# A change to a kernel

A Trainium2 kernel in Tile for eight cores. Each change is traced through the code before it is run; then its result is given, and at the end why.

## The inputs

From the reference program:

~~~python
D_MODEL = 2048
BATCH = 1
SEQ = 256
DEPTH = 2
CHUNK = 64
N_MIXERS = 2
N_LAYERS_A = (DEPTH + 1) // 2
N_LAYERS_B = DEPTH // 2
HEAD_DIM = 64
N_Q_HEADS = D_MODEL // HEAD_DIM
N_KV_HEADS = max(4, N_Q_HEADS // 8)
GQA_GROUP = N_Q_HEADS // N_KV_HEADS
WINDOW = 128
WIN_CHUNKS = WINDOW // CHUNK
QKV_WIDTH = (N_Q_HEADS + 2 * N_KV_HEADS) * HEAD_DIM
SGU_CHUNK = 128
SGU_WIDTH = D_MODEL
SGU_GROUPS = 16
SGU_GROUP_DIM = SGU_WIDTH // SGU_GROUPS
D_FF = -(-8 * D_MODEL // (3 * 256)) * 256
N_MOD = 6
EPS = 1e-6
NEG_INF = -1e30
kernel_name = "hybrid_swa_sink_gmlp_adaln_trunk"
_drawn_inputs = setup_float32
def setup_float32(seed: int = 0) -> dict:
    key = jax.random.key(0)
    ks = jax.random.split(key, 20)
    f32 = jnp.float32
    D = D_MODEL
    T = SGU_CHUNK
    nrm = lambda k, shape, s: jax.random.normal(k, shape, f32) * s
    return {
        "x": nrm(ks[0], (BATCH, SEQ, D), 1.0),
        "c": nrm(ks[1], (BATCH, D), 1.0),
        "w_ada": nrm(ks[2], (DEPTH, D, N_MOD * D), 0.5 * D ** -0.5),
        "b_ada": nrm(ks[3], (DEPTH, N_MOD * D), 0.02),
        "attn_w_qkv": nrm(ks[4], (N_LAYERS_A, D, QKV_WIDTH), D ** -0.5),
        "attn_q_gain": 1.0 + nrm(ks[5], (N_LAYERS_A, HEAD_DIM), 0.05),
        "attn_k_gain": 1.0 + nrm(ks[6], (N_LAYERS_A, HEAD_DIM), 0.05),
        "attn_sinks": nrm(ks[7], (N_LAYERS_A, N_Q_HEADS), 0.5),
        "attn_w_o": nrm(ks[8], (N_LAYERS_A, N_Q_HEADS * HEAD_DIM, D), (N_Q_HEADS * HEAD_DIM) ** -0.5),
        "sgu_w_in": nrm(ks[9], (N_LAYERS_B, D, 2 * SGU_WIDTH), D ** -0.5),
        "sgu_v_gain": 1.0 + nrm(ks[10], (N_LAYERS_B, SGU_WIDTH), 0.05),
        "sgu_w_s": nrm(ks[11], (N_LAYERS_B, SGU_GROUPS, T, T), T ** -0.5),
        "sgu_b_s": 1.0 + nrm(ks[12], (N_LAYERS_B, SGU_GROUPS, T), 0.05),
        "sgu_w_out": nrm(ks[13], (N_LAYERS_B, SGU_WIDTH, D), SGU_WIDTH ** -0.5),
        "ffn_w_gate": nrm(ks[14], (DEPTH, D, D_FF), D ** -0.5),
        "ffn_w_up": nrm(ks[15], (DEPTH, D, D_FF), D ** -0.5),
        "ffn_w_down": nrm(ks[16], (DEPTH, D_FF, D), D_FF ** -0.5),
    }
def setup_float32(seed=0):
    import zlib
    import numpy as np
    out = dict(_drawn_inputs(seed))
    spreads = {}
    factors = {'attn_q_gain': 8.0,
     'attn_k_gain': 8.0,
     'attn_sinks': 8.0,
     'sgu_v_gain': 6.197,
     'sgu_b_s': 5.385}
    for name, (base, spread) in spreads.items():
        noise = np.random.default_rng([zlib.crc32(name.encode()), seed]).standard_normal(out[name].shape)
        drawn = base * np.exp(spread * noise) if base else spread * noise
        out[name] = __import__('jax').numpy.asarray(drawn.astype(out[name].dtype))
    for name, factor in factors.items():
        out[name] = (out[name] * factor).astype(out[name].dtype)
    return out
def setup_inputs():
    return {k: jnp.asarray(v).astype(jnp.bfloat16) for k, v in setup_float32(0).items()}
~~~

## The kernel

This version passes the check below. Lines that stand in the diff are not repeated here, as marked.

~~~python
import numpy as np
from concourse import mybir, bass
from concourse.masks import make_identity
R8 = ("core_a", "core_b", "hbm")
G = [list(range(8))]
BF = mybir.dt.bfloat16
F32 = mybir.dt.float32
AF = mybir.ActivationFunctionType
OP = mybir.AluOpType
AX = mybir.AxisListType
EPS = 1e-6
# ... lines 12 to 17 stand in the diff
        "sgu_w_s": (None, R8, None, None),
        "sgu_b_s": (None, R8, None),
        "sgu_w_out": (None, None, R8),
        "ffn_w_gate": (None, None, R8),
        "ffn_w_up": (None, None, R8),
        "ffn_w_down": (None, R8, None),
    }
def _tables():
    p = np.arange(128)
    q = (p % 64)[:, None].astype(np.float64)
    c = np.arange(128)[None, :]
    d1 = np.abs(q + 64 - c)
    d2 = np.where(c < 64, np.abs(q - c), np.abs(q + 64 - (c - 64)))
    dist = np.concatenate([d1, d2], axis=1).astype(np.float32)
    cols = np.arange(16)[None, :]
    head = 4 * (cols // 2) + 2 * (cols % 2) + (p // 64)[:, None]
    slopes = (-(2.0 ** (-8.0 * (head + 1) / 32))).astype(np.float32)
    return dist, slopes
def kernel(tc, ins, outs):
    nc = tc.nc
    out = outs[0]
    x = ins["x"]
    dist_np, slopes_np = _tables()
    dist_d = nc.inline_tensor(dist_np, name="dist_tab")
    slope_d = nc.inline_tensor(slopes_np, name="slope_tab")
    pools = []
    def pool(*a, **k):
        cm = tc.tile_pool(*a, **k)
        p = cm.__enter__()
        pools.append(cm)
        return p
    cst = pool(name="cst", bufs=1)
    act = pool(name="act", bufs=1)
    wk = pool(name="wk", bufs=2)
    wts = pool(name="wts", bufs=1)
    ps = pool(name="ps", bufs=8, space=bass.MemoryType.PSUM)
# ... lines 54 to 59 stand in the diff
        d = nc.sync.dma_start(out=o, in_=i)
        last.append(d)
        K = 3
        if len(last) > K:
            tc.add_manual_dep(
                d.ins, last[-1 - K].ins.name,
                mybir.DependencyInfo(mybir.DependencyClass.Sync, mybir.DependencyReason.DATA),
# ... lines 67 to 119 stand in the diff
    nc.scalar.dma_start(out=dist[:], in_=dist_d[:, :])
# ... lines 121 to 179 stand in the diff
    nc.gpsimd.memset(blk[:], 0.0)
    nc.gpsimd.memset(blk[0:64, 0:64], 1.0 / 64)
    nc.gpsimd.memset(blk[64:128, 64:128], 1.0 / 64)
    onesf = cst.tile([128, 128], F32, name="onesf")
    nc.gpsimd.memset(onesf[:], 1.0)
    mhalf = cst.tile([128, 1], F32, name="mhalf")
    nc.gpsimd.memset(mhalf[:], -0.5)
    epsb = cst.tile([128, 1], F32, name="epsb")
# ... lines 188 to 193 stand in the diff
    nc.vector.tensor_copy(out=cT[:], in_=b0[:, 0:16])
    b1 = bank(BF, "ba_ps")
    nc.tensor.transpose(b1[:, 0:24], ba_rows[:], ident[0:24, 0:24])
    baT = cst.tile([128, 24], F32, name="baT")
    nc.vector.tensor_copy(out=baT[:], in_=b1[:, 0:24])
    mod = {}
    def ada(l, m, dst=None):
        w = wada[l, m]
        acc = bank(name="ada_ps")
        for t in range(2):
            for k in range(16):
                nc.tensor.matmul(acc[:, t:t + 1], lhsT=w[:, k, 128 * t:128 * t + 128], rhs=cT[:, k:k + 1], start=(k == 0), stop=(k == 15))
        if dst is None:
            o = cst.tile([128, 2], F32, name=f"mod{l}{m}")[:]
        else:
            o = dst
        i = 2 * (6 * l + m)
        if m in (1, 4):
            nc.vector.scalar_tensor_tensor(out=o, in0=acc[:, 0:2], scalar=1.0, in1=baT[:, i:i + 2], op0=OP.add, op1=OP.add)
# ... lines 213 to 254 stand in the diff
    nc.vector.tensor_copy(out=sink[:], in_=sink_b[:])
    kb = act.tile([128, 256], BF, name="kb")
    kmid = act.tile([128, 128], BF, name="kmid")
# ... lines 258 to 291 stand in the diff
        keys = {0: kb[:, 0:64], 1: kb[:, 0:128], 2: kmid[:, :], 3: kb[:, 128:256]}
        for t in range(2):
            for nl in range(2):
                n = 2 * h + nl
                i = 2 * t + nl
                kk = keys[n]
                w = kk.shape[1]
                for hh in range(2):
                    pr = slice(64 * hh, 64 * hh + 64)
                    nc.tensor.matmul(sp[pr, 128 * i:128 * i + w], lhsT=q[pr, t, 64 * nl:64 * nl + 64], rhs=kk[pr, :], start=True, stop=True)
        for t in range(2):
            for nl in range(2):
                n = 2 * h + nl
                i = 2 * t + nl
                w = 64 if n == 0 else 128
                d0 = 128 if n in (0, 2) else 0
                if n == 0:
                    nc.gpsimd.memset(sb[:, i, 64:128], NEG)
                nc.vector.scalar_tensor_tensor(out=sb[:, i, 0:w], in0=dist[:, d0:d0 + w], scalar=slope[:, t:t + 1], in1=sp[:, 128 * i:128 * i + w], op0=OP.mult, op1=OP.add)
        mx = wk.tile([128, 4], F32, name="mx")
        nc.vector.reduce_max(out=mx[:], in_=sb[:], axis=AX.X)
        nm = wk.tile([128, 4], F32, name="nm")
        es = wk.tile([128, 4], F32, name="es")
        sm = wk.tile([128, 4], F32, name="sm")
        for t in range(2):
            nc.vector.tensor_scalar(out=nm[:, 2 * t:2 * t + 2], in0=mx[:, 2 * t:2 * t + 2], scalar1=sink[:, t:t + 1], scalar2=-1.0, op0=OP.max, op1=OP.mult)
        p = sb
        for i in range(4):
            nc.scalar.activation(out=p[:, i, :], in_=sb[:, i, :], func=AF.Exp, bias=nm[:, i:i + 1], accum_out=sm[:, i:i + 1])
        for t in range(2):
            nc.scalar.activation(out=es[:, 2 * t:2 * t + 2], in_=nm[:, 2 * t:2 * t + 2], func=AF.Exp, bias=sink[:, t:t + 1])
        nc.vector.tensor_tensor(out=sm[:], in0=sm[:], in1=es[:], op=OP.add)
        rc = wk.tile([128, 4], F32, name="rc")
        nc.vector.reciprocal(out=rc[:], in_=sm[:])
# ... lines 326 to 331 stand in the diff
        pT = wk.tile([128, 4, 128], BF, name="pT", tag="h1k", bufs=4)
        nc.vector.tensor_copy(out=pT[:].rearrange("p i q -> p (i q)"), in_=pt[:, 0:512])
        oa = bank(name="o_ps")
        vals = {0: vb[:, 0, :], 1: vb[:, 0, :], 2: vmid[:, :], 3: vb[:, 1, :]}
        for t in range(2):
            for nl in range(2):
                i = 2 * t + nl
                for hh in range(2):
                    nc.tensor.matmul(oa[64 * hh:64 * hh + 64, 128 * t + 64 * nl:128 * t + 64 * nl + 64], lhsT=vals[2 * h + nl], rhs=pT[:, i, 64 * hh:64 * hh + 64], start=True, stop=True)
        om = wk.tile([128, 256], BF, name="om", tag="om")
        nc.scalar.copy(out=om[:], in_=oa[:, 0:256])
        return om
    def gather(mine, name, n=256):
        g = big8(name)
        with tc.collective(replica_groups=G, shared_outs=[g[:]], sems=1) as cc:
            inc = cc.remote_dma_broadcast_einops(g[:, :, 0:n], mine, remote_sem=cc.sems[0], repeat="R p f -> S p R f")
            cc.wait_inc(cc.sems[0], inc, acquire=[g[:]])
        return g
    shm = {}
    def proj_res(h, w, g, gate):
        acc = bank(name="proj_ps")
        for t in range(2):
            for k in range(16):
                nc.tensor.matmul(acc[:, 128 * t:128 * t + 128], lhsT=w[:, k, 128 * t:128 * t + 128], rhs=g[:, k // 2, 128 * (k % 2):128 * (k % 2) + 128], start=(k == 0), stop=(k == 15))
        for t in range(2):
            nc.vector.scalar_tensor_tensor(out=resT[:, h, t, :], in0=acc[:, 128 * t:128 * t + 128], scalar=gate[:, t:t + 1], in1=resT[:, h, t, :], op0=OP.mult, op1=OP.add)
    def send_x(h, l, m_sh, m_sc):
        mine = wk.tile([128, 2, 130], BF, name="xs")
        for t in range(2):
            nc.scalar.activation(out=mine[:, t, 0:128], in_=resT[:, h, t, :], func=AF.Identity, scale=mod[l, m_sc][:, t:t + 1], bias=0.0)
        nc.gpsimd.tensor_copy(out=mine[:, :, 128], in_=mod[l, m_sh])
        nc.gpsimd.memset(mine[:, :, 129], 0.0)
        sq = wk.tile([128, 2, 128], BF, name="sqx", tag="sqx")
        nc.vector.tensor_tensor(out=sq[:], in0=resT[:, h, :, :], in1=resT[:, h, :, :], op=OP.mult)
        sp = bank(name="ssx_ps")
        for t in range(2):
            nc.tensor.matmul(sp[:, 0:1], lhsT=sq[:, t, :], rhs=ones[:, 0:1], start=(t == 0), stop=(t == 1))
        s0 = wk.tile([128, 1], F32, name="s0")
        nc.vector.tensor_copy(out=s0[:], in_=sp[:, 0:1])
        g = big8("xg")
        sa = act.tile([128, 8], F32, tag="sva", bufs=4, name="sa")
        with tc.collective(replica_groups=G, shared_outs=[g[:], sa[:]], sems=2) as cc:
            i2 = cc.remote_dma_broadcast_einops(sa[:].unsqueeze(2), s0[:], remote_sem=cc.sems[1], repeat="R p f -> S p R f")
# ... lines 375 to 380 stand in the diff
        nc.gpsimd.tensor_tensor(out=rs[:], in0=rs[:], in1=mhalf[:], op=OP.pow)
        dg = wk.tile([128, 128], F32, name="dg")
        nc.vector.tensor_scalar(out=dg[:], in0=ident[:], scalar1=rs[:], scalar2=None, op0=OP.mult)
        tp = bank(name="rs_ps")
# ... lines 385 to 415 stand in the diff
        nc.vector.tensor_tensor(out=t1[:], in0=acc[:, 0:128], in1=rsb[:], op=OP.mult)
# ... lines 417 to 422 stand in the diff
            for j in range(4):
                f = 4 * q + j
                for k in range(6):
                    nc.tensor.matmul(acc[:, 128 * j:128 * j + 128], lhsT=d[:, k, 128 * f:128 * f + 128], rhs=at[:, k, :], start=(k == 0), stop=(k == 5))
# ... lines 427 to 463 stand in the diff
        nc.tensor.transpose(bk[:, 128 * g:128 * g + 128], ws_sb[:, g, :], ident[:])
    nc.vector.tensor_copy(out=wsT[:].rearrange("p g t -> p (g t)"), in_=bk[:, 0:256])
# ... lines 466 to 538 stand in the diff
        for t in range(2):
            nc.tensor.transpose(ft[:, 128 * t:128 * t + 128], fb[:, t, :], ident[:])
        fm = wk.tile([128, 256], BF, name="fm", tag="vs")
# ... lines 542 to 546 stand in the diff
~~~

## The check

Each version is built for the chip and then run in the instruction-level simulator with its race detector on. The run must end, and the outputs must be finite and agree with the reference within bounds. A version can fail by a data race, a semaphore race, a deadlock, NaN or inf, wrong values, a read of memory that it has not written, or a refusal by the build. The simulator fills memory that was never written with NaN and refuses most reads of bytes that still belong to an earlier tile. Tile gives a tile its slot at its first write; tiles of one tag take their slots in the order in which the code first writes them, while other ready work may be reordered; a deadlock over slots is found when the kernel is built.

## Change 1, to the kernel above

~~~diff
--- before.py
+++ after.py
@@ -12,6 +12,7 @@
 NEG = -1e30
 def input_shard_spec():
     return {
+        "x": (None, None, R8),
         "attn_sinks": (None, R8),
         "attn_w_o": (None, None, R8),
         "sgu_v_gain": (None, R8),
@@ -54,6 +55,15 @@
     def bank(dtype=F32, name="bank"):
         n = 512 if dtype == F32 else 1024
         return ps.tile([128, n], dtype, tag="bank", name=name)
+    ctx = tc.manual_schedule(engines={mybir.EngineType.SP, mybir.EngineType.PE, mybir.EngineType.Activation})
+    ctx.__enter__()
+    c_sb = cst.tile([16, 128], BF, name="c_sb")
+    nc.scalar.dma_start(out=c_sb[:], in_=ins["c"][0, :].rearrange("(k p) -> k p", p=128))
+    xo = cst.tile([128, 2, 256], BF, name="xo")
+    nc.sync.dma_start(out=xo[:], in_=x[0, :, :].rearrange("(h p) f -> p h f", p=128))
+    nc.scalar.preload_act_table_set("silu_and_others")
+    ident = cst.tile([128, 128], BF, name="ident")
+    make_identity(nc, ident[:])
     pid = nc.sync.partition_id()
     last = []
     def wdma(o, i):
@@ -67,53 +77,41 @@
                 reason="bounded load backlog",
             )
         return d
-    c_sb = cst.tile([16, 128], BF, name="c_sb")
-    nc.scalar.dma_start(out=c_sb[:], in_=ins["c"][0, :].rearrange("(k p) -> k p", p=128))
-    ident = cst.tile([128, 128], BF, name="ident")
-    make_identity(nc, ident[:])
     def w8(name):
-        return wts.tile([128, 16, 256], BF, tag="w8", bufs=5, name=name)
+        return wts.tile([128, 16, 256], BF, tag="w8", bufs=6, name=name)
     def big(name):
-        return act.tile([128, 16, 130], BF, tag="big", bufs=6, name=name)
+        return act.tile([128, 16, 128], BF, tag="big", bufs=2, name=name)
     def big8(name):
-        return act.tile([128, 8, 260], BF, tag="big", bufs=6, name=name)
+        return act.tile([128, 8, 260], BF, tag="gat", bufs=4, name=name)
+    def load_half(t, c0, n, src, parts=2):
+        kk = 16 // parts
+        for q in range(parts):
+            wdma(t[:, kk * q:kk * q + kk, c0:c0 + n], src[128 * kk * q:128 * kk * (q + 1), :].rearrange("(k p) f -> p k f", p=128))
     wada = {}
     def load_ada(l, m):
         t = w8(f"ada{l}{m}")
-        for hf in range(2):
-            wdma(
-                t[:, 8 * hf:8 * hf + 8, :],
-                ins["w_ada"][l, 1024 * hf:1024 * hf + 1024, bass.ds(pid * 256 + m * 2048, 256)].rearrange("(k p) f -> p k f", p=128),
-            )
+        load_half(t, 0, 256, ins["w_ada"][l, :, bass.ds(pid * 256 + m * 2048, 256)])
         wada[l, m] = t
     ba_rows = cst.tile([24, 128], BF, name="ba_rows")
+    load_ada(0, 1)
     for l in range(2):
         nc.sync.dma_start(
             out=ba_rows[12 * l:12 * l + 12, :],
             in_=ins["b_ada"][l, :].rearrange("(m r f) -> r m f", m=6, r=8)[bass.ds(pid, 1)].rearrange("o m (t p) -> (o m) t p", p=128),
         )
-    load_ada(0, 1)
-    xr = []
-    for h in range(2):
-        t = big(f"xr{h}")[:].rearrange("p a b -> p (a b)")[:, 0:2048]
-        wdma(t, x[0, 128 * h:128 * h + 128, :])
-        xr.append(t)
     load_ada(0, 0)
     wq = w8("wq")
     wkv = w8("wkv")
     wq_src = ins["attn_w_qkv"][0]
-    for hf in range(2):
-        rows = slice(1024 * hf, 1024 * hf + 1024)
-        ks = slice(8 * hf, 8 * hf + 8)
-        wdma(wq[:, ks, :], wq_src[rows, bass.ds(pid * 256, 256)].rearrange("(k p) f -> p k f", p=128))
+    load_half(wq, 0, 256, wq_src[:, bass.ds(pid * 256, 256)])
     kvh = pid // 2
     for cdst, base in ((0, 2048), (64, 2048), (128, 2304)):
-        wdma(wkv[:, :, cdst:cdst + 64], wq_src[:, bass.ds(kvh * 64 + base, 64)].rearrange("(k p) f -> p k f", p=128))
+        load_half(wkv, cdst, 64, wq_src[:, bass.ds(kvh * 64 + base, 64)], 1)
     wo = w8("wo")
-    for hf in range(2):
-        wdma(wo[:, 8 * hf:8 * hf + 8, :], ins["attn_w_o"][0, 1024 * hf:1024 * hf + 1024, :].rearrange("(k p) f -> p k f", p=128))
-    xo = cst.tile([128, 2, 256], BF, name="xo")
-    nc.sync.dma_start(out=xo[:], in_=x[0, :, bass.ds(pid * 256, 256)].rearrange("(h p) f -> p h f", p=128))
+    load_half(wo, 0, 256, ins["attn_w_o"][0, :, :])
+    load_ada(0, 2)
+    load_ada(0, 4)
+    load_ada(0, 3)
     slope = cst.tile([128, 2], F32, name="slope")
     nc.sync.dma_start(out=slope[:], in_=slope_d[:, bass.ds(pid * 2, 2)])
     dist = cst.tile([128, 256], F32, name="dist")
@@ -121,59 +119,57 @@
     sink_b = cst.tile([128, 2], BF, name="sink_b")
     gains_b = cst.tile([128, 2], BF, name="gains_b")
     for hh in range(2):
-        nc.scalar.dma_start(
+        nc.gpsimd.dma_start(
             out=sink_b[64 * hh:64 * hh + 64, :],
             in_=ins["attn_sinks"][0:1, :].rearrange("o (t hh) -> o hh t", hh=2)[:, hh, :].to_broadcast([64, 2]),
         )
-        nc.scalar.dma_start(out=gains_b[64 * hh:64 * hh + 64, 0:1], in_=ins["attn_q_gain"][0, :].rearrange("(d o) -> d o", o=1))
-        nc.scalar.dma_start(out=gains_b[64 * hh:64 * hh + 64, 1:2], in_=ins["attn_k_gain"][0, :].rearrange("(d o) -> d o", o=1))
+        nc.gpsimd.dma_start(out=gains_b[64 * hh:64 * hh + 64, 0:1], in_=ins["attn_q_gain"][0, :].rearrange("(d o) -> d o", o=1))
+        nc.gpsimd.dma_start(out=gains_b[64 * hh:64 * hh + 64, 1:2], in_=ins["attn_k_gain"][0, :].rearrange("(d o) -> d o", o=1))
     vg_b = cst.tile([128, 2], BF, name="vg_b")
-    nc.scalar.dma_start(out=vg_b[:], in_=ins["sgu_v_gain"][0, :].rearrange("(t p) -> p t", p=128))
+    nc.gpsimd.dma_start(out=vg_b[:], in_=ins["sgu_v_gain"][0, :].rearrange("(t p) -> p t", p=128))
     bs_b = cst.tile([128, 2, 128], BF, name="bs_b")
-    nc.scalar.dma_start(out=bs_b[:], in_=ins["sgu_b_s"][0:1, :, :].to_broadcast([128, 2, 128]))
+    nc.gpsimd.dma_start(out=bs_b[:], in_=ins["sgu_b_s"][0:1, :, :].to_broadcast([128, 2, 128]))
     ws_sb = cst.tile([128, 2, 128], BF, name="ws_sb")
-    nc.scalar.dma_start(out=ws_sb[:], in_=ins["sgu_w_s"][0, :, :, :].rearrange("g t s -> t g s"))
-    load_ada(0, 2)
-    load_ada(0, 4)
-    load_ada(0, 3)
-    def load_ffn(l):
-        a = wts.tile([128, 16, 768], BF, tag="ffn", bufs=3, name=f"fa{l}")
-        b = wts.tile([128, 16, 768], BF, tag="ffn", bufs=3, name=f"fb{l}")
-        d = wts.tile([128, 6, 2048], BF, tag="wd", bufs=1, name=f"wd{l}")
-        g_s, u_s, d_s = ins["ffn_w_gate"][l], ins["ffn_w_up"][l], ins["ffn_w_down"][l]
-        def cols(dst, off, src, lo, n, parts):
-            kk = 16 // parts
-            for q in range(parts):
-                wdma(dst[:, kk * q:kk * q + kk, off:off + n],
-                     src[128 * kk * q:128 * kk * (q + 1), lo:lo + n].rearrange("(k p) f -> p k f", p=128))
-        cols(a, 0, g_s, 0, 384, 4)
-        cols(a, 384, u_s, 0, 384, 4)
-        cols(b, 0, g_s, 384, 320, 4)
-        cols(b, 320, u_s, 640, 64, 1)
-        cols(b, 384, u_s, 384, 256, 2)
-        nc.gpsimd.memset(d[0:64, 5, :], 0.0)
-        for k in range(5):
-            wdma(d[:, k, :], d_s[128 * k:128 * k + 128, :])
-        wdma(d[64:128, 5, :], d_s[640:704, :])
-        return a, b, d
-    ffn0 = load_ffn(0)
+    nc.gpsimd.dma_start(out=ws_sb[:], in_=ins["sgu_w_s"][0, :, :, :].rearrange("g t s -> t g s"))
+    wd = wts.tile([128, 6, 2048], BF, name="wd")
+    nc.gpsimd.memset(wd[0:64, 5, :], 0.0)
+    ats = []
+    for h in range(2):
+        at = act.tile([128, 6, 128], BF, name=f"ffact{h}")
+        nc.gpsimd.memset(at[0:64, 5, :], 0.0)
+        ats.append(at)
+    ffw = {}
+    def load_a(l):
+        a = wts.tile([128, 16, 768], BF, tag="fa", bufs=2, name=f"fa{l}")
+        b = wts.tile([128, 16, 640], BF, tag="fb", bufs=1, name=f"fb{l}")
+        load_half(a, 0, 448, ins["ffn_w_gate"][l, :, 0:448], 4)
+        load_half(b, 0, 384, ins["ffn_w_up"][l, :, 0:384], 4)
+        ffw[l] = (a, b)
+    def load_bd(l):
+        a, b = ffw[l]
+        load_half(b, 384, 256, ins["ffn_w_gate"][l, :, 448:704], 2)
+        load_half(a, 448, 320, ins["ffn_w_up"][l, :, 384:704], 4)
+        d_s = ins["ffn_w_down"][l]
+        for k, lo in enumerate((0, 128, 256, 448, 576)):
+            wdma(wd[:, k, :], d_s[lo:lo + 128, :])
+        wdma(wd[64:128, 5, :], d_s[384:448, :])
+    load_a(0)
+    load_bd(0)
     load_ada(0, 5)
     load_ada(1, 1)
     load_ada(1, 0)
     wsg = {}
     for part, base in ((1, 2048), (0, 0)):
         wsg[part] = w8(f"wsg{part}")
-        for hf in range(2):
-            wdma(wsg[part][:, 8 * hf:8 * hf + 8, :],
-                 ins["sgu_w_in"][0, 1024 * hf:1024 * hf + 1024, bass.ds(pid * 256 + base, 256)].rearrange("(k p) f -> p k f", p=128))
+        load_half(wsg[part], 0, 256, ins["sgu_w_in"][0, :, bass.ds(pid * 256 + base, 256)])
     load_ada(1, 2)
     wout = w8("wout")
-    for hf in range(2):
-        wdma(wout[:, 8 * hf:8 * hf + 8, :], ins["sgu_w_out"][0, 1024 * hf:1024 * hf + 1024, :].rearrange("(k p) f -> p k f", p=128))
+    load_half(wout, 0, 256, ins["sgu_w_out"][0, :, :])
     load_ada(1, 4)
     load_ada(1, 3)
+    load_a(1)
     load_ada(1, 5)
-    ffn1 = load_ffn(1)
+    load_bd(1)
     ones = cst.tile([128, 128], BF, name="ones")
     nc.gpsimd.memset(ones[:], 1.0)
     blk = cst.tile([128, 128], BF, name="blk")
@@ -188,6 +184,7 @@
     nc.gpsimd.memset(epsb[:], EPS)
     c_act = cst.tile([16, 128], BF, name="c_act")
     nc.scalar.activation(out=c_act[:], in_=c_sb[:], func=AF.Silu)
+    nc.scalar.preload_act_table_set("natural_log_exp_and_others")
     b0 = bank(BF, "cT_ps")
     nc.tensor.transpose(b0[:, 0:16], c_act[:], ident[0:16, 0:16])
     cT = cst.tile([128, 16], BF, name="cT")
@@ -213,42 +210,12 @@
         else:
             nc.vector.tensor_tensor(out=o, in0=acc[:, 0:2], in1=baT[:, i:i + 2], op=OP.add)
         mod[l, m] = o
-    mod_mine = cst.tile([128, 4], F32, name="mod_mine")
-    mod_all = cst.tile([128, 8, 4], F32, name="mod_all")
-    ada(0, 1, mod_mine[:, 0:2])
-    ada(0, 0, mod_mine[:, 2:4])
-    with tc.collective(replica_groups=G, shared_outs=[mod_all[:]], sems=1) as cc:
-        inc = cc.remote_dma_broadcast_einops(mod_all[:], mod_mine[:], remote_sem=cc.sems[0], repeat="R p f -> S p R f")
-        cc.wait_inc(cc.sems[0], inc, acquire=[mod_all[:]])
-    xnT = [big(f"xnT{h}") for h in range(2)]
-    h1T = [big(f"h1T{h}") for h in range(2)]
-    for h in range(2):
-        ss = wk.tile([128, 1], F32, name="ss")
-        nc.scalar.activation(out=h1T[h][:].rearrange("p a b -> p (a b)")[:, 0:2048], in_=xr[h], func=AF.Square, accum_out=ss[:])
-        rs = wk.tile([128, 1], F32, name="rs")
-        nc.vector.tensor_scalar(out=rs[:], in0=ss[:], scalar1=1.0 / 2048, scalar2=EPS, op0=OP.mult, op1=OP.add)
-        nc.gpsimd.tensor_tensor(out=rs[:], in0=rs[:], in1=mhalf[:], op=OP.pow)
-        nc.vector.tensor_scalar(out=xr[h], in0=xr[h], scalar1=rs[:], scalar2=None, op0=OP.mult)
-        for g in range(2):
-            bk = bank(BF, "xt_ps")
-            for j in range(8):
-                nc.tensor.transpose(bk[:, 128 * j:128 * j + 128], xr[h][:, 128 * (8 * g + j):128 * (8 * g + j) + 128], ident[:])
-            eng = nc.vector.tensor_copy if g else nc.scalar.copy
-            eng(out=xnT[h][:, 8 * g:8 * g + 8, 0:128], in_=bk[:].rearrange("p (k r) -> p k r", r=128))
     resT = act.tile([128, 2, 2, 128], F32, name="resT")
     bk = bank(BF, "xo_ps")
     for h in range(2):
         for t in range(2):
             nc.tensor.transpose(bk[:, (2 * h + t) * 128:(2 * h + t) * 128 + 128], xo[:, h, 128 * t:128 * t + 128], ident[:])
     nc.vector.tensor_copy(out=resT[:].rearrange("p h t r -> p (h t r)"), in_=bk[:, 0:512])
-    for k in range(16):
-        sc = mod_all[:, k // 2, k % 2:k % 2 + 1]
-        sh = mod_all[:, k // 2, 2 + k % 2:3 + k % 2]
-        for h in range(2):
-            if (k + h) % 2 == 0:
-                nc.vector.tensor_scalar(out=h1T[h][:, k, 0:128], in0=xnT[h][:, k, 0:128], scalar1=sc, scalar2=sh, op0=OP.mult, op1=OP.add)
-            else:
-                nc.scalar.activation(out=h1T[h][:, k, 0:128], in_=xnT[h][:, k, 0:128], func=AF.Identity, scale=sc, bias=sh)
     gk = cst.tile([128, 1], F32, name="gk")
     nc.vector.scalar_tensor_tensor(out=gk[:], in0=gains_b[:, 0:1], scalar=0.125, in1=gains_b[:, 1:2], op0=OP.mult, op1=OP.mult)
     sink = cst.tile([128, 2], F32, name="sink")
@@ -258,34 +225,66 @@
     vb = act.tile([128, 2, 64], BF, name="vb")
     vmid = act.tile([128, 64], BF, name="vmid")
     qn = [None, None]
-    def qkv(h):
+    shq = cst.tile([128, 4], F32, name="shq")
+    shv = cst.tile([128, 64], F32, name="shv")
+    qacc = [None, None]
+    vacc = [None, None]
+    def qkv_mm(h, j):
+        g = xg[h][0]
+        n = 129 if h == 0 else 128
+        if j == 0:
+            qacc[h] = bank(name="qkv_ps")
+        if j < 3:
+            w = wq[:, :, 128 * j:128 * j + 128] if j < 2 else wkv[:, :, 0:128]
+            for k in range(16):
+                nc.tensor.matmul(qacc[h][:, 132 * j:132 * j + n], lhsT=w[:, k, :], rhs=xk(g, k, n), start=(k == 0), stop=(k == 15))
+            return
+        vacc[h] = bank(name="v_ps")
+        for k in range(16):
+            nc.tensor.matmul(vacc[h][:, 0:64], lhsT=xk(g, k, 128), rhs=wkv[:, k, 128:192], start=(k == 0), stop=(k == 15))
+        if h == 0:
+            for k in range(16):
+                nc.tensor.matmul(vacc[h][:, 64:128], lhsT=g[:, k // 2, 130 * (k % 2) + 128:130 * (k % 2) + 129].to_broadcast([128, 128]), rhs=wkv[:, k, 128:192], start=(k == 0), stop=(k == 15))
+    def qk_norm(h):
+        rsb, rsx = xg[h][1], xg[h][2]
         r = slice(128 * h, 128 * h + 128)
-        acc = bank(name="qkv_ps")
+        a3 = qacc[h][:, 0:396].rearrange("p (j c) -> p j c", j=3)
+        if h == 0:
+            nc.vector.tensor_copy(out=shq[:, 0:3], in_=a3[:, :, 128])
+            nc.vector.tensor_tensor(out=shq[:, 3:4], in0=shq[:, 2:3], in1=gk[:], op=OP.mult)
+        tq = wk.tile([128, 3, 128], F32, name="tq")
+        nc.vector.tensor_tensor(out=tq[:], in0=a3[:, :, 0:128], in1=rsb[:].unsqueeze(1).to_broadcast([128, 3, 128]), op=OP.mult)
+        sq = wk.tile([128, 3, 128], BF, name="sq")
         for j in range(3):
-            for k in range(16):
-                nc.tensor.matmul(acc[:, 128 * j:128 * j + 128], lhsT=(wq[:, k, 128 * j:128 * j + 128] if j < 2 else wkv[:, k, 0:128]), rhs=h1T[h][:, k, 0:128], start=(k == 0), stop=(k == 15))
-        va = bank(name="v_ps")
-        for k in range(16):
-            nc.tensor.matmul(va[:, 0:64], lhsT=h1T[h][:, k, 0:128], rhs=wkv[:, k, 128:192], start=(k == 0), stop=(k == 15))
-        sq = wk.tile([128, 384], BF, name="sq")
-        nc.scalar.activation(out=sq[:], in_=acc[:, 0:384], func=AF.Square)
+            nc.scalar.activation(out=sq[:, j, :], in_=tq[:, j, :], func=AF.Square, bias=shq[:, j:j + 1])
+        kg = wk.tile([128, 128], F32, name="kg")
+        nc.vector.tensor_scalar(out=kg[:], in0=tq[:, 2, :], scalar1=gk[:], scalar2=shq[:, 3:4], op0=OP.mult, op1=OP.add)
         sp = bank(name="sqs_ps")
-        nc.tensor.matmul(sp[:, 0:384], lhsT=blk[:], rhs=sq[:], start=True, stop=True)
-        rr = wk.tile([128, 384], F32, name="rr", bufs=1)
-        nc.scalar.activation(out=rr[:], in_=sp[:, 0:384], func=AF.Ln, bias=epsb[:])
-        nc.scalar.activation(out=rr[:], in_=rr[:], func=AF.Exp, scale=-0.5)
+        nc.tensor.matmul(sp[:, 0:384], lhsT=blk[:], rhs=sq[:].rearrange("p j r -> p (j r)"), start=True, stop=True)
+        rr = wk.tile([128, 3, 128], F32, name="rr", bufs=1)
+        rf = rr[:].rearrange("p j r -> p (j r)")
+        nc.scalar.activation(out=rf, in_=sp[:, 0:384], func=AF.Ln, bias=epsb[:])
+        nc.scalar.activation(out=rf, in_=rf, func=AF.Exp, scale=-0.5)
         q = wk.tile([128, 2, 128], BF, name="qn")
-        nc.vector.tensor_tensor(out=q[:].rearrange("p t r -> p (t r)"), in0=acc[:, 0:256], in1=rr[:, 0:256], op=OP.mult)
-        nc.vector.scalar_tensor_tensor(out=kb[:, r], in0=acc[:, 256:384], scalar=gk[:], in1=rr[:, 256:384], op0=OP.mult, op1=OP.mult)
-        nc.scalar.copy(out=vb[:, h, :], in_=va[:, 0:64])
+        for j in range(2):
+            nc.vector.scalar_tensor_tensor(out=q[:, j, :], in0=tq[:, j, :], scalar=shq[:, j:j + 1], in1=rr[:, j, :], op0=OP.add, op1=OP.mult)
+        nc.vector.tensor_tensor(out=kb[:, r], in0=kg[:], in1=rr[:, 2, :], op=OP.mult)
+        qn[h] = q
         if h == 0:
             nc.gpsimd.tensor_copy(out=kmid[:, 64:128], in_=kb[:, 64:128])
+        else:
+            nc.gpsimd.tensor_copy(out=kmid[:, 0:64], in_=kb[:, 128:192])
+    def v_evac(h):
+        rsx = xg[h][2]
+        if h == 0:
+            nc.vector.tensor_copy(out=shv[:], in_=vacc[h][:, 64:128])
+        nc.vector.scalar_tensor_tensor(out=vb[:, h, :], in0=vacc[h][:, 0:64], scalar=rsx[:], in1=shv[:], op0=OP.mult, op1=OP.add)
+        if h == 0:
             nc.gpsimd.tensor_copy(out=vmid[64:128, :], in_=vb[64:128, 0, :])
         else:
-            nc.gpsimd.tensor_copy(out=kmid[:, 0:64], in_=kb[:, 128:192])
             nc.gpsimd.tensor_copy(out=vmid[0:64, :], in_=vb[0:64, 1, :])
-        qn[h] = q
-    def attn(h):
+    pns = [None, None]
+    def attn_s(h):
         q = qn[h]
         sp = bank(name="s_ps")
         sb = wk.tile([128, 4, 128], F32, name="sb")
@@ -326,6 +325,9 @@
         pn = wk.tile([128, 4, 128], BF, name="pn", tag="h1k", bufs=4)
         for i in range(4):
             nc.vector.tensor_scalar(out=pn[:, i, :], in0=p[:, i, :], scalar1=rc[:, i:i + 1], scalar2=None, op0=OP.mult)
+        pns[h] = pn
+    def attn_v(h):
+        pn = pns[h]
         pt = bank(BF, "pt_ps")
         for i in range(4):
             nc.tensor.transpose(pt[:, 128 * i:128 * i + 128], pn[:, i, :], ident[:])
@@ -375,6 +377,8 @@
             i1 = cc.remote_dma_broadcast_einops(g[:], mine[:].rearrange("p t r -> p (t r)"), remote_sem=cc.sems[0], repeat="R p f -> S p R f")
             cc.wait_inc(cc.sems[1], i2, acquire=[sa[:]])
             cc.wait_inc(cc.sems[0], i1, acquire=[g[:]])
+        return g, sa
+    def recv_x(g, sa):
         rs = wk.tile([128, 1], F32, name="rsx")
         nc.vector.reduce_sum(out=rs[:], in_=sa[:], axis=AX.X)
         nc.vector.tensor_scalar(out=rs[:], in0=rs[:], scalar1=1.0 / 2048, scalar2=EPS, op0=OP.mult, op1=OP.add)
@@ -385,31 +389,34 @@
         nc.tensor.matmul(tp[:, 0:128], lhsT=onesf[:], rhs=dg[:], start=True, stop=True)
         rsb = wk.tile([128, 128], F32, name="rsb")
         nc.scalar.copy(out=rsb[:], in_=tp[:, 0:128])
-        return g, rsb
+        return g, rsb, rs
     def xk(g, k, n):
         return g[:, k // 2, 130 * (k % 2):130 * (k % 2) + n]
-    def ffn(h, l, g, rsb, shw, wts3):
-        a, b, d = wts3
+    def silu_pair(h, j, acc, g, rsb, shw):
+        at = ats[h]
+        v = acc[:].rearrange("p (i c) -> p i c", i=2)
+        if h == 0:
+            nc.vector.tensor_copy(out=shw[:, 2 * j:2 * j + 2], in_=v[:, :, 128])
+        t1 = wk.tile([128, 2, 128], F32, name="t1", tag="t1")
+        nc.vector.tensor_tensor(out=t1[:], in0=v[:, :, 0:128], in1=rsb[:].unsqueeze(1).to_broadcast([128, 2, 128]), op=OP.mult)
+        s = wk.tile([128, 128], F32, name="sil", tag="sil", bufs=4)
+        nc.scalar.activation(out=s[:], in_=t1[:, 0, :], func=AF.Silu, bias=shw[:, 2 * j:2 * j + 1])
+        nc.vector.scalar_tensor_tensor(out=at[:, j, :], in0=t1[:, 1, :], scalar=shw[:, 2 * j + 1:2 * j + 2], in1=s[:], op0=OP.add, op1=OP.mult)
+    def ffn_gu(h, l, j, shw):
+        g, rsb = xg[h][0], xg[h][1]
         n = 129 if h == 0 else 128
-        at = act.tile([128, 6, 128], BF, tag="ffact", bufs=2, name="ffact")
-        nc.gpsimd.memset(at[0:64, 5, :], 0.0)
-        pairs = [(a, 0, 384), (a, 128, 512), (a, 256, 640), (b, 0, 384), (b, 128, 512)]
-        for j, (w, og, ou) in enumerate(pairs):
-            acc = bank(name="gu_ps")
-            for i, o in enumerate((og, ou)):
+        acc = bank(name="gu_ps")
+        a, b = ffw[l]
+        if j < 5:
+            pair = ((a, 128 * j), (b, 128 * j)) if j < 3 else ((b, 384 + 128 * (j - 3)), (a, 512 + 128 * (j - 3)))
+            for i, (w, o) in enumerate(pair):
                 for k in range(16):
                     nc.tensor.matmul(acc[:, 256 * i:256 * i + n], lhsT=w[:, k, o:o + 128], rhs=xk(g, k, n), start=(k == 0), stop=(k == 15))
-            v = acc[:].rearrange("p (i c) -> p i c", i=2)
-            if h == 0:
-                nc.vector.tensor_copy(out=shw[:, 2 * j:2 * j + 2], in_=v[:, :, 128])
-            t1 = wk.tile([128, 2, 128], F32, name="t1", tag="t1")
-            nc.vector.tensor_tensor(out=t1[:], in0=v[:, :, 0:128], in1=rsb[:].unsqueeze(1).to_broadcast([128, 2, 128]), op=OP.mult)
-            s = wk.tile([128, 128], F32, name="sil", tag="sil", bufs=4)
-            nc.scalar.activation(out=s[:], in_=t1[:, 0, :], func=AF.Silu, bias=shw[:, 2 * j:2 * j + 1])
-            nc.vector.scalar_tensor_tensor(out=at[:, j, :], in0=t1[:, 1, :], scalar=shw[:, 2 * j + 1:2 * j + 2], in1=s[:], op0=OP.add, op1=OP.mult)
-        acc = bank(name="gu_ps")
+            silu_pair(h, j, acc, g, rsb, shw)
+            return
+        at = ats[h]
         for k in range(16):
-            nc.tensor.matmul(acc[:, 0:n], lhsT=b[:, k, 256:384], rhs=xk(g, k, n), start=(k == 0), stop=(k == 15))
+            nc.tensor.matmul(acc[:, 0:n], lhsT=a[:, k, 384:512], rhs=xk(g, k, n), start=(k == 0), stop=(k == 15))
         if h == 0:
             nc.vector.tensor_copy(out=shw[:, 10:11], in_=acc[:, 128:129])
         t1 = wk.tile([128, 128], F32, name="t1b", tag="sil", bufs=4)
@@ -417,6 +424,8 @@
         s = wk.tile([128, 128], F32, name="silb", tag="sil", bufs=4)
         nc.scalar.activation(out=s[64:128, :], in_=t1[0:64, :], func=AF.Silu, bias=shw[0:64, 10:11])
         nc.vector.scalar_tensor_tensor(out=at[64:128, 5, :], in0=t1[64:128, :], scalar=shw[64:128, 10:11], in1=s[64:128, :], op0=OP.add, op1=OP.mult)
+    def ffn_down(h):
+        d, at = wd, ats[h]
         dp = big("dp")
         for q in range(4):
             acc = bank(name="dn_ps")
@@ -427,37 +436,124 @@
             eng = nc.vector.tensor_copy if q % 2 else nc.scalar.copy
             eng(out=dp[:, 4 * q:4 * q + 4, 0:128], in_=acc[:].rearrange("p (j r) -> p j r", r=128))
         return dp
-    def reduce_res(h, dp, gate):
+    def send_red(dp):
         rv = big8("rv")
         with tc.collective(replica_groups=G, shared_outs=[rv[:]], sems=1) as cc:
-            inc = cc.remote_dma_broadcast_einops(rv[:, :, 0:256].rearrange("p s (t r) -> p s t r", t=2), dp[:, :, 0:128].rearrange("p (s t) r -> p s t r", s=8), remote_sem=cc.sems[0], rearrange="R p S t f -> S p R t f")
+            inc = cc.remote_dma_broadcast_einops(rv[:, :, 0:256].rearrange("p s (t r) -> p s t r", t=2), dp[:, :, :].rearrange("p (s t) r -> p s t r", s=8), remote_sem=cc.sems[0], rearrange="R p S t f -> S p R t f")
             cc.wait_inc(cc.sems[0], inc, acquire=[rv[:]])
+        return rv
+    def recv_red(h, rv, gate):
         acc = bank(name="red_ps")
         for r in range(8):
             nc.tensor.matmul(acc[:, 0:256], lhsT=ident[:], rhs=rv[:, r, 0:256], start=(r == 0), stop=(r == 7))
         for t in range(2):
             nc.vector.scalar_tensor_tensor(out=resT[:, h, t, :], in0=acc[:, 128 * t:128 * t + 128], scalar=gate[:, t:t + 1], in1=resT[:, h, t, :], op0=OP.mult, op1=OP.add)
-    qkv(0)
-    om0 = attn(0)
-    og0 = gather(om0[:], "og")
-    qkv(1)
-    om1 = attn(1)
-    og1 = gather(om1[:], "og")
+    shz = cst.tile([128, 4], F32, name="shz")
+    zz = [{}, {}]
+    sgv = [None, None]
+    def sgu_z(h, part):
+        g, rsb = xg[h][0], xg[h][1]
+        n = 129 if h == 0 else 128
+        acc = bank(name="z_ps")
+        for t in range(2):
+            for k in range(16):
+                nc.tensor.matmul(acc[:, 256 * t:256 * t + n], lhsT=wsg[part][:, k, 128 * t:128 * t + 128], rhs=xk(g, k, n), start=(k == 0), stop=(k == 15))
+        v = acc[:].rearrange("p (i c) -> p i c", i=2)
+        if h == 0:
+            nc.vector.tensor_copy(out=shz[:, 2 * part:2 * part + 2], in_=v[:, :, 128])
+        t1 = wk.tile([128, 2, 128], F32, name="zt", tag="t1")
+        nc.vector.tensor_tensor(out=t1[:], in0=v[:, :, 0:128], in1=rsb[:].unsqueeze(1).to_broadcast([128, 2, 128]), op=OP.mult)
+        z = wk.tile([128, 2, 128], BF, name=f"z{part}", tag="h1k", bufs=4)
+        for t in range(2):
+            nc.scalar.activation(out=z[:, t, :], in_=t1[:, t, :], func=AF.Gelu, bias=shz[:, 2 * part + t:2 * part + t + 1])
+        zz[h][part] = z
+    def sgu_v(h):
+        z = zz[h][1]
+        sq = wk.tile([128, 2, 128], BF, name="sqv", tag="sqx")
+        nc.vector.tensor_tensor(out=sq[:], in0=z[:], in1=z[:], op=OP.mult)
+        sp = bank(name="ssv_ps")
+        for t in range(2):
+            nc.tensor.matmul(sp[:, 0:1], lhsT=sq[:, t, :], rhs=ones[:, 0:1], start=(t == 0), stop=(t == 1))
+        s0 = wk.tile([128, 1], F32, name="sv0")
+        nc.vector.tensor_copy(out=s0[:], in_=sp[:, 0:1])
+        sva = act.tile([128, 8], F32, tag="sva", bufs=4, name="sva")
+        with tc.collective(replica_groups=G, shared_outs=[sva[:]], sems=1) as cc:
+            inc = cc.remote_dma_broadcast_einops(sva[:].unsqueeze(2), s0[:], remote_sem=cc.sems[0], repeat="R p f -> S p R f")
+            cc.wait_inc(cc.sems[0], inc, acquire=[sva[:]])
+        vt = bank(BF, "vt_ps")
+        for t in range(2):
+            nc.tensor.transpose(vt[:, 128 * t:128 * t + 128], z[:, t, :], ident[:])
+        sgv[h] = (sva, vt)
+    def sgu_mix(h):
+        sva, vt = sgv[h]
+        rv = wk.tile([128, 1], F32, name="rv1")
+        nc.vector.reduce_sum(out=rv[:], in_=sva[:], axis=AX.X)
+        nc.vector.tensor_scalar(out=rv[:], in0=rv[:], scalar1=1.0 / 2048, scalar2=EPS, op0=OP.mult, op1=OP.add)
+        nc.gpsimd.tensor_tensor(out=rv[:], in0=rv[:], in1=mhalf[:], op=OP.pow)
+        vs = wk.tile([128, 256], BF, name="vs", tag="vs")
+        nc.vector.tensor_scalar(out=vs[:], in0=vt[:, 0:256], scalar1=rv[:], scalar2=None, op0=OP.mult)
+        sv = bank(name="sv_ps")
+        ym = wk.tile([128, 256], BF, name="ym", tag="om")
+        for t in range(2):
+            nc.tensor.matmul(sv[:, 128 * t:128 * t + 128], lhsT=vs[:, 128 * t:128 * t + 128], rhs=wsT[:, t, :], start=True, stop=True)
+        for t in range(2):
+            yt = wk.tile([128, 128], F32, name="yt", tag="sil", bufs=4)
+            nc.vector.scalar_tensor_tensor(out=yt[:], in0=sv[:, 128 * t:128 * t + 128], scalar=vg[:, t:t + 1], in1=bs_b[:, t, :], op0=OP.mult, op1=OP.add)
+            nc.vector.tensor_tensor(out=ym[:, 128 * t:128 * t + 128], in0=yt[:], in1=zz[h][0][:, t, :], op=OP.mult)
+        return ym
+    xg = [None, None]
+    dps = [None, None]
+    og = [None, None]
+    def send(h, l, a, b):
+        xg[h] = send_x(h, l, a, b)
+    def recv(h):
+        xg[h] = recv_x(*xg[h])
+    ada(0, 1)
+    ada(0, 0)
+    send(0, 0, 0, 1)
+    send(1, 0, 0, 1)
+    recv(0)
+    for j in range(4):
+        qkv_mm(0, j)
+    recv(1)
+    qkv_mm(1, 0)
+    qk_norm(0)
+    v_evac(0)
+    qkv_mm(1, 1)
+    attn_s(0)
+    qkv_mm(1, 2)
+    qkv_mm(1, 3)
+    qk_norm(1)
+    v_evac(1)
+    og[0] = gather(attn_v(0)[:], "og")
+    attn_s(1)
     ada(0, 2)
     ada(0, 4)
     ada(0, 3)
+    proj_res(0, wo, og[0], mod[0, 2])
+    send(0, 0, 3, 4)
+    og[1] = gather(attn_v(1)[:], "og")
+    nc.scalar.preload_act_table_set("silu_and_others")
+    proj_res(1, wo, og[1], mod[0, 2])
+    send(1, 0, 3, 4)
     shw0 = cst.tile([128, 11], F32, name="shw0")
     shw1 = cst.tile([128, 11], F32, name="shw1")
-    xg = [None, None]
-    for h, og in enumerate((og0, og1)):
-        proj_res(h, wo, og, mod[0, 2])
-        xg[h] = send_x(h, 0, 3, 4)
-    dps = []
-    for h in range(2):
-        dps.append(ffn(h, 0, *xg[h], shw0, ffn0))
+    recv(0)
+    for j in range(6):
+        ffn_gu(0, 0, j, shw0)
+    recv(1)
+    dps[0] = send_red(ffn_down(0))
+    for j in range(3):
+        ffn_gu(1, 0, j, shw0)
     ada(0, 5)
     ada(1, 1)
     ada(1, 0)
+    recv_red(0, dps[0], mod[0, 5])
+    for j in range(3, 6):
+        ffn_gu(1, 0, j, shw0)
+    send(0, 1, 0, 1)
+    nc.scalar.preload_act_table_set("gelu_and_others")
+    dps[1] = send_red(ffn_down(1))
     wsT = cst.tile([128, 2, 128], BF, name="wsT")
     bk = bank(BF, "ws_ps")
     for g in range(2):
@@ -466,73 +562,38 @@
     nc.gpsimd.memset(wsT[64:128, :, 0:64], 0.0)
     vg = cst.tile([128, 2], F32, name="vg")
     nc.vector.tensor_copy(out=vg[:], in_=vg_b[:])
-    for h in range(2):
-        reduce_res(h, dps[h], mod[0, 5])
-        xg[h] = send_x(h, 1, 0, 1)
-    shz = cst.tile([128, 4], F32, name="shz")
-    def sgu(h, g, rsb):
-        n = 129 if h == 0 else 128
-        zz = {}
-        for part in (1, 0):
-            acc = bank(name="z_ps")
-            for t in range(2):
-                for k in range(16):
-                    nc.tensor.matmul(acc[:, 256 * t:256 * t + n], lhsT=wsg[part][:, k, 128 * t:128 * t + 128], rhs=xk(g, k, n), start=(k == 0), stop=(k == 15))
-            v = acc[:].rearrange("p (i c) -> p i c", i=2)
-            if h == 0:
-                nc.vector.tensor_copy(out=shz[:, 2 * part:2 * part + 2], in_=v[:, :, 128])
-            t1 = wk.tile([128, 2, 128], F32, name="zt", tag="t1")
-            nc.vector.tensor_tensor(out=t1[:], in0=v[:, :, 0:128], in1=rsb[:].unsqueeze(1).to_broadcast([128, 2, 128]), op=OP.mult)
-            z = wk.tile([128, 2, 128], BF, name=f"z{part}", tag="h1k", bufs=4)
-            for t in range(2):
-                nc.scalar.activation(out=z[:, t, :], in_=t1[:, t, :], func=AF.Gelu, bias=shz[:, 2 * part + t:2 * part + t + 1])
-            zz[part] = z
-            if part == 1:
-                sq = wk.tile([128, 2, 128], BF, name="sqv", tag="sqx")
-                nc.gpsimd.tensor_tensor(out=sq[:], in0=z[:], in1=z[:], op=OP.mult)
-                sp = bank(name="ssv_ps")
-                for t in range(2):
-                    nc.tensor.matmul(sp[:, 0:1], lhsT=sq[:, t, :], rhs=ones[:, 0:1], start=(t == 0), stop=(t == 1))
-                s0 = wk.tile([128, 1], F32, name="sv0")
-                nc.vector.tensor_copy(out=s0[:], in_=sp[:, 0:1])
-                sva = act.tile([128, 8], F32, tag="sva", bufs=4, name="sva")
-                with tc.collective(replica_groups=G, shared_outs=[sva[:]], sems=1) as cc:
-                    inc = cc.remote_dma_broadcast_einops(sva[:].unsqueeze(2), s0[:], remote_sem=cc.sems[0], repeat="R p f -> S p R f")
-                    cc.wait_inc(cc.sems[0], inc, acquire=[sva[:]])
-                vt = bank(BF, "vt_ps")
-                for t in range(2):
-                    nc.tensor.transpose(vt[:, 128 * t:128 * t + 128], z[:, t, :], ident[:])
-        rv = wk.tile([128, 1], F32, name="rv1")
-        nc.vector.reduce_sum(out=rv[:], in_=sva[:], axis=AX.X)
-        nc.vector.tensor_scalar(out=rv[:], in0=rv[:], scalar1=1.0 / 2048, scalar2=EPS, op0=OP.mult, op1=OP.add)
-        nc.gpsimd.tensor_tensor(out=rv[:], in0=rv[:], in1=mhalf[:], op=OP.pow)
-        vs = wk.tile([128, 256], BF, name="vs", tag="vs")
-        nc.vector.tensor_scalar(out=vs[:], in0=vt[:, 0:256], scalar1=rv[:], scalar2=None, op0=OP.mult)
-        sv = bank(name="sv_ps")
-        ym = wk.tile([128, 256], BF, name="ym", tag="om")
-        for t in range(2):
-            nc.tensor.matmul(sv[:, 128 * t:128 * t + 128], lhsT=vs[:, 128 * t:128 * t + 128], rhs=wsT[:, t, :], start=True, stop=True)
-        for t in range(2):
-            yt = wk.tile([128, 128], F32, name="yt", tag="sil", bufs=4)
-            nc.vector.scalar_tensor_tensor(out=yt[:], in0=sv[:, 128 * t:128 * t + 128], scalar=vg[:, t:t + 1], in1=bs_b[:, t, :], op0=OP.mult, op1=OP.add)
-            nc.vector.tensor_tensor(out=ym[:, 128 * t:128 * t + 128], in0=yt[:], in1=zz[0][:, t, :], op=OP.mult)
-        return ym
-    yg = []
-    for h in range(2):
-        ym = sgu(h, *xg[h])
-        yg.append(gather(ym[:], "yg"))
+    recv(0)
+    sgu_z(0, 1)
+    recv_red(1, dps[1], mod[0, 5])
+    send(1, 1, 0, 1)
+    sgu_z(0, 0)
+    sgu_v(0)
     ada(1, 2)
+    recv(1)
+    sgu_z(1, 1)
+    og[0] = gather(sgu_mix(0)[:], "yg")
+    sgu_z(1, 0)
+    sgu_v(1)
+    nc.scalar.preload_act_table_set("silu_and_others")
     ada(1, 4)
     ada(1, 3)
+    proj_res(0, wout, og[0], mod[1, 2])
+    send(0, 1, 3, 4)
+    og[1] = gather(sgu_mix(1)[:], "yg")
+    proj_res(1, wout, og[1], mod[1, 2])
+    send(1, 1, 3, 4)
+    recv(0)
+    for j in range(6):
+        ffn_gu(0, 1, j, shw1)
+    recv(1)
+    dps[0] = send_red(ffn_down(0))
+    for j in range(3):
+        ffn_gu(1, 1, j, shw1)
     ada(1, 5)
-    for h in range(2):
-        proj_res(h, wout, yg[h], mod[1, 2])
-        xg[h] = send_x(h, 1, 3, 4)
-    dps = []
-    for h in range(2):
-        dps.append(ffn(h, 1, *xg[h], shw1, ffn1))
-    for h in range(2):
-        reduce_res(h, dps[h], mod[1, 5])
+    for j in range(3, 6):
+        ffn_gu(1, 1, j, shw1)
+    def final(h):
+        recv_red(h, dps[h], mod[1, 5])
         fb = wk.tile([128, 2, 128], BF, name="fb", tag="vs")
         nc.scalar.copy(out=fb[:], in_=resT[:, h, :, :])
         ft = bank(BF, "ft_ps")
@@ -542,5 +603,9 @@
         nc.vector.tensor_copy(out=fm[:], in_=ft[:, 0:256])
         fg = gather(fm[:], "fg")
         nc.sync.dma_start(out=out[0, 128 * h:128 * h + 128, :].rearrange("r (c f) -> r c f", c=8), in_=fg[:, :, 0:256])
+    dps[1] = send_red(ffn_down(1))
+    final(0)
+    final(1)
+    ctx.__exit__(None, None, None)
     for cm in reversed(pools):
         cm.__exit__(None, None, None)
~~~

### Trace

1. Hunks in order.
 - Spec: `x` sharded on its last axis.
 - `tc.manual_schedule` over SP, PE, Activation; early `c_sb`, `xo`; table preloads.
 - `w8` bufs 5→6; `big` 6→2 and [128,16,128]; new tag `gat` bufs 4; `load_half`; load order changed.
 - Small loads moved to `nc.gpsimd`.
 - `load_ffn` becomes `load_a`/`load_bd`, tags `fa` (2), `fb` (1), one untagged `wd` tile, two `ats` tiles.
 - First norm, `mod_all` and `xr` removed; `qkv` split, with shift columns `shq`, `shv`.
 - `attn`, `send_x`, `ffn`, `reduce_res`, `sgu` split and interleaved across `h`.
 - Tail: `final(h)`, then `ctx.__exit__`.

2. Input x. Local x is [1,256,256], and `x[0, :, :].rearrange("(h p) f -> p h f", p=128)` gives [128,2,256], the shape of `xo`. The removed full-row reads were the only others. Consistent.

3. Shift and scale. `send(0, 0, 0, 1)` means m_sh=0, m_sc=1, and `ada` adds 1.0 for m=1. Both `ada` calls come before the first send, and `resT` is written from `xo_ps` above them.

4. Is the folded QKV right? `qacc` holds 132*3 = 396 fp32, 1584 bytes, inside one bank. Column 128 of each j for h=0 is W^T·shift. `tq = acc*rsb`, `sq=(tq+shq)^2`, `q=(tq+shq)*rr`, `kg=tq*gk+shq[2]*gk`, times rr. All agree with rs*(x*sc)+sh. For v, rows lie on partitions, so scalar `rsx` is the row statistic, and the broadcast lhsT puts the shift product in every row of columns 64:128. The groups in a bank run one after another; by the Trainium skill on PSUM, a later `first_mm` clears bits and not data, so finished columns survive. Closed.

5. FFN columns. a: gate 0:448 at 0, up 384:704 at 448. b: up 0:384 at 0, gate 448:704 at 384. j=0: gate 0:128, up 0:128. j=3: b 384 is gate 448, a 512 is up 448. j=4: gate 576, up 576. j=5: a 384:512 is gate 384:448 then up 384:448. Down rows (0,128,256,448,576) plus 384:448 in partitions 64:128 of chunk 5 match. Rows 0:64 of chunk 5 are zeroed in both `wd` and `ats`. The indices are right.

6. Space, bytes per partition.
 - wts: w8 49152, fa 49152, fb 20480, wd 24576 = 143360.
 - act: big 8192, gat 16640, ffact 3072, resT 2048, kb 512, kmid 256, vb 256, vmid 128, sva 128 = 31232.
 - wk: sb 4096, five small ones 320, h1k 4096, om 1024, xs 1088, sqx 1024, s0/sv0/rsx/rv1 256, dg 1024, rsb 1024, t1 2048, sil 2048, tq 3072, sq 1536, kg 1024, rr 1536, qn 1024, vs 1024 = 27264.
 - cst: c_sb, c_act, ident, ba_rows, ones, blk 1536; xo, dist 2048; onesf, bs_b, ws_sb, wsT 2048; shv 256; baT 96; mods 384; shw 128; small ones about 350 = about 6850.
 
 Sum about 208700, against about 208 KiB. It fits by roughly 4 KiB.

7. `w8` slots on SP. Order: ada01, ada00, wq, wkv, wo, ada02 fill six. ada04 takes ada01's slot, ada03 takes ada00's. ada05 waits for wq (last read by `qkv_mm(1, 1)`), ada11 for wkv, ada10 for ada02, wsg1 for ada04, wsg0 for ada03, ada12 for wo, wout for ada05, ada14 for ada11, ada13 for ada10, ada15 for wsg1. Each release depends on PE work that needs only earlier loads, as far as these tiles go. Which queue issues the collectives is not printed.

8. `wd`. The old code made a new tile per layer: `d = wts.tile([128, 6, 2048], BF, tag="wd", bufs=1, name=f"wd{l}")`, so layer 1's load waited for the release of `wd0`. Now there is one tile, made once: `wd = wts.tile([128, 6, 2048], BF, name="wd")`. Both `load_bd(0)` and `load_bd(1)` run `wdma(wd[:, k, :], d_s[lo:lo + 128, :])`. Who is the last writer before the first reader? In the code, `load_bd(1)` stands after `load_ada(1, 5)`, above `ones = cst.tile(...)`. The first read is in `ffn_down(0)` of layer 0, with `d, at = wd, ats[h]`, far below. Dependencies follow the access history in traced order. So layer 1's writes order only behind layer 0's writes, and every layer 0 down matmul orders behind layer 1's writes.

9. Would that merely give layer 0 layer 1's down weights? The engines must first be able to reach that state. SP keeps its written order: `load_a(1)`, `load_ada(1, 5)`, `load_bd(1)`. `load_a(1)` first writes `fb1`, tag `fb`, `bufs=1`, so it needs `fb0` released. `fb0` is read by `ffn_gu(h, 0, j)` for j=0..4 and both h. The last reader is `ffn_gu(1, 0, 4)`.
 PE keeps its written order too: `ffn_gu(0,0,0..5)`, recv(1), `ffn_down(0)`, `ffn_gu(1,0,0..2)`, adas, `recv_red(0, ...)`, `ffn_gu(1,0,3..5)`. The first `ffn_down(0)` matmul needs `wd[:, 0, :]` from `load_bd(1)`.
 Cycle: PE `ffn_down(0)` waits for the `wd` load of `load_bd(1)`; that load stands behind the `fb1` load on SP; the `fb1` load waits for the release of `fb0`; that release waits for `ffn_gu(1, 0, 4)`, which stands behind `ffn_down(0)` on PE. Closed loop.

10. Can reordering save it? SP and PE are both in the manual schedule. `wdma` also adds a Sync edge to the load four earlier, which chains the `wd` loads to the `fb1` loads. A second loop exists: `ada15` needs wsg1's slot, read by `sgu_z(1, 1)`, later on PE than `ffn_down(0)`. The dependence is on every core and every schedule.

11. Remaining places. `gat` (4): xg0, xg1, og0, xg0', then og1 takes xg0's after `qkv_mm(0, 3)`; xg1' takes xg1's; no stall. `h1k` (4): pn0, pT0, pn1, pT1, then four z tiles after them; fine. `rsx` and `rsb` (2): third users come after `qk_norm(0)` and `v_evac(0)`. PSUM has about six live banks at most near `attn_s(0)`. `shw1` is made before its use. `ats` rewrites in layer 1 come after their layer 0 reads in code order, unlike `wd`.

12. Weighing. The single `wd` tile, overwritten in traced order before layer 0 reads it, would give wrong values if the kernel could run. The slot cycle with `fb` comes before that, on every schedule, and a slot deadlock is found at build. The tight space total is a lesser risk. The forecast is a deadlock.

Verdict before the run: it deadlocks (chance of passing: 5 in 100).

### Result

The version deadlocked.

~~~text
concourse.bass_interp.DeadlockException: Deadlock detected!
Tile wout_215 (needed by I-216, InstDMACopy from kernel.py::70) is waiting for a slot of tag 'w8' of pool 'wts' (bufs=6); all of that tag's slots are held by ada05_197, ada10_203, ada11_200, ada12_212, wsg0_209, wsg1_206.
If the tiles on a line above must be live at the same time, raise bufs= for their tag or give some of them another tag.
Core 0, ins I-217, InstDMACopy from kernel.py::70 deadlocked waiting for instruction I-216, InstDMACopy from kernel.py::70 to start in instruction I-217
Core 0, ins I-219, InstDMACopy from kernel.py::70 deadlocked waiting for instruction I-217, InstDMACopy from kernel.py::70 to start in instruction I-219
Core 0, ins I-223, InstDMACopy from kernel.py::70 deadlocked waiting for instruction I-222, InstDMACopy from kernels/tile_own_be06506418c
~~~

## Trying a fix

Steps 8 and 9 found it. `wout` needs the slot of `ada05`, whose reads stand behind `ffn_down(0)` on PE, which waits for `load_bd(1)`, behind `wout` on SP. The message is cut. That call has to stand after layer 0's last `wd` read.

~~~diff
--- before.py
+++ after.py
@@ -170,5 +170,4 @@
     load_a(1)
     load_ada(1, 5)
-    load_bd(1)
     ones = cst.tile([128, 128], BF, name="ones")
     nc.gpsimd.memset(ones[:], 1.0)
@@ -555,4 +554,5 @@
     nc.scalar.preload_act_table_set("gelu_and_others")
     dps[1] = send_red(ffn_down(1))
+    load_bd(1)
     wsT = cst.tile([128, 2, 128], BF, name="wsT")
     bk = bank(BF, "ws_ps")
~~~

Layer 0's down matmuls now depend only on `load_bd(0)`, so PE reaches the reads that free `ada05`, `fb0` and `wsg1`. The moved loads still precede their readers and add no space. On SP they stay behind `ada15`, which needs only `sgu_z(1, 1)`. What remains is what the deadlock hid: races around the reused `gat` slots, and values. A pass is likely. Chance of passing: 80 in 100.

The patched version passed the check.

The pass confirms that PE reaches layer 0's down matmuls and that no second fault was hidden, though the patched version was not run on a chip. The patch cures the fault and keeps the change. It gives up no load order on SP, where no printed instruction stands between the two places. A `wd` tile per layer with tag `wd` and `bufs=1`, zeroed each time, would be another way; no run tested it. The forecast's "which needs only `sgu_z(1, 1)`" is false: `ada(1, 2)` frees the slot of `ada12` first.

## Why change 1 failed

The deciding rule is that Tile's dependencies follow the traced order of accesses, while SP and PE, named in `tc.manual_schedule`, keep their written order. Before the change, a new `wd{l}` tile per layer, tag `wd`, `bufs=1`, protected these lines: layer 1's load waited for the release of layer 0's tile, and no layer 0 read depended on it.

On a chip. The build stops while the instructions are being ordered, so no program exists and nothing reaches a chip.

The trace in hindsight. The forecast was right; steps 8 and 9 decided it, with `wd` overwritten in traced order before `ffn_down(0)` reads it.

Step 7 is false: "Each release depends on PE work that needs only earlier loads". The release of `ada05` depends on `ada(0, 5)`, which stands on PE behind `ffn_down(0)` and so needs the later `load_bd(1)`.

Step 10 is false: "the load four earlier". With K = 3 and `d` already appended, `last[-1 - K]` is three earlier.

Steps 7 and 10 give `ada15` the slot of `wsg1`. Slots come from a free pool, and PE runs `ada(1, 2)`, the last reader of `ada12`, before `sgu_z(1, 1)`, so the slot of `ada12` comes free first. `ada(1, 2)` also stands behind `ffn_down(0)`, so the loop of step 10 closes either way.

The `fb` cycle of step 9 and that `ada15` loop are real, but SP stops first at `wout`. The patched version has neither loop, nor the wrong weights of steps 9 and 12. It keeps the same tiles and passes, which settles the space doubt.

To carry over. When per-layer tiles become one tile made once, check that each later layer's load is written after the earlier layer's last read. If queues keep written order, follow every slot wait ahead of that load to the reads that free it.
